# Transformer block: differential attention, state-space scan, gated convolutional feed-forward

A Trainium2 kernel in Tile, and a series of changes to it. Each change is traced through the code, then its result is given.

The kernel projects normalized tokens, runs differential attention on the tensor engine while the z projection and the state-space scan fill its gaps, and then mixes both results into `x1` and runs a gated feed-forward network. Every fp32 operand of a dense product is split into a high and a low part, and `mm3` adds three products in PSUM. The up projection works on 2 x 2 blocks with Winograd's seven products per `Unit`, and the last loop projects down each half of 512 tokens, which is normalized before it is stored. Several norms are generators (`rstd_steps`) that other loops advance step by step. Pools with a fixed number of slots per tag order the reuse of memory, and while `self.pin` is set the matmuls stay in program order.

## The inputs

The reference program's inputs, by name, type and shape:

~~~text
x: float32 [1, 1024, 1024]
c: float32 [1, 1024]
ctx: float32 [1, 256, 1024]
c_ctx: float32 [1024]
w_mod: float32 [1, 1024, 6144]
b_mod: float32 [1, 6144]
norm1_g: float32 [1, 1024]
w_in: float32 [1, 1024, 4128]
conv_w: float32 [1, 3, 1536]
conv_b: float32 [1, 1536]
a_log: float32 [1, 2, 16]
dt_bias: float32 [1, 2, 16]
d_skip: float32 [1, 2, 16]
ssd_norm_g: float32 [1, 1024]
lam_q1: float32 [1, 64]
lam_k1: float32 [1, 64]
lam_q2: float32 [1, 64]
lam_k2: float32 [1, 64]
subln_g: float32 [1, 128]
w_out: float32 [1, 1536, 1024]
norm2_g: float32 [1, 1024]
w_up: float32 [1, 1024, 5632]
ffn_conv_w: float32 [1, 3, 2816]
ffn_conv_b: float32 [1, 2816]
w_down: float32 [1, 2816, 1024]
final_g: float32 [1024]
~~~

## The kernel

This version passes the check below. Parts that the changes do not touch are left out, as marked.

~~~python
import math
from contextlib import ExitStack
import numpy as np
import concourse.bass as bass
import concourse.tile as tile
from concourse import mybir
F32 = mybir.dt.float32
F32R = mybir.dt.float32r
AF = mybir.ActivationFunctionType
ALU = mybir.AluOpType
AX = mybir.AxisListType
PSUM = bass.MemoryType.PSUM
DRAM = bass.MemoryType.DRAM
P = 128
D = 1024
KT = D // P
SEQ = 1024
CTX = 256
TOK = SEQ + CTX
NT = TOK // P
CT = CTX // P
NL = SEQ // P
NH = 16
HD = 64
INNER = 1024
NG = 2
NS = 128
DA_H = 4
QK = 64
VD = 128
FF = 2816
NJ = FF // P
EPS = 1e-6
LAM_INIT = 0.8 - 0.6 * math.exp(-0.3 * 0)
GRID_W = 64
A_FILL = 0.9
FIRST_GAP = 12.0
S_BUFS = 6
Y_STEP0 = 4
B_FILL = 1.0
U_X, U_B, U_C, U_Z, U_Q, U_K = 0, 8, 10, 12, 20, 24
def r32(ap):
    return ap.bitcast(F32)
class Prog:
    def __init__(self, tc, io, dbg=None):
        self.tc, self.nc, self.io, self.dbg = tc, tc.nc, io, dbg or {}
        self.pin = False
    def pool(self, es, name, bufs=1, side="left", space=None):
        kw = dict(name=name, bufs=bufs, reuse_waits="tile")
        if space is not None:
            kw["space"] = space
        if space is None:
            kw["side"] = side
        if space is DRAM:
            kw.pop("reuse_waits")
        return es.enter_context(self.tc.tile_pool(**kw))
    def stat_pool(self, es, name, bufs):
        p = self.pool(es, name, bufs, space=PSUM)
        return lambda n: p.tile([P, 512], F32, tag="st", name=n)
    def split(self, hi, lo, src, lo_eng=None):
        nc = self.nc
        nc.scalar.copy(hi, src)
        (lo_eng or nc.vector).tensor_tensor(out=lo, in0=src, in1=hi, op=ALU.subtract)
    def load_w(self, src, kt=KT, w=P, gain=None):
        nc, wp = self.nc, self.wp
        raw = wp.tile([P, kt, w], F32, tag="raw", bufs=self.w_raw, name="w_raw")
        hi = wp.tile([P, kt, w], F32R, tag="hi", bufs=self.w_split, name="w_hi")
        lo = wp.tile([P, kt, w], F32R, tag="lo", bufs=self.w_split, name="w_lo")
        nc.sync.dma_start(raw, src)
        if gain is not None:
            nc.gpsimd.tensor_tensor(out=raw, in0=raw, in1=gain.unsqueeze(2).broadcast_to([P, kt, w]), op=ALU.mult)
        self.split(hi, lo, raw, nc.gpsimd)
        return hi, lo
    def pe(self, ins):
        if self.pin:
            self.tc.keep_in_program_order(ins)
        return ins
    def mm(self, out, lhsT, rhs, start=True, stop=True):
        self.pe(self.nc.tensor.matmul(out, lhsT=lhsT, rhs=rhs, start=start, stop=stop))
    def mm3(self, out, lhs, rhs, first, last):
        self.mm(out, lhs[0], rhs[0], first, False)
        self.mm(out, lhs[1], rhs[0], False, False)
        self.mm(out, lhs[0], rhs[1], False, last)
    def dense(self, out, w, xhi, xlo, t0, n):
        kt = w[0].shape[1]
        for k in range(kt):
            self.mm3(out, (w[0][:, k, :], w[1][:, k, :]),
                     (xhi[:, k, t0:t0 + n], xlo[:, k, t0:t0 + n]), k == 0, k == kt - 1)
    def col_sums(self, sp, pp, src):
        *_, part = self.col_sum_steps(sp, pp, src, len(src))
        return part
    def col_sum_steps(self, sp, pp, src, n):
        nc = self.nc
        for i, s in enumerate(src):
            m = s.shape[-1]
            sq = sp.tile([P, 512], F32, name="sq", bufs=self.sq_bufs)
# ... lines 97 to 103 left out
        part = sp.tile([P, 512], F32, name="part", bufs=1)
        nc.scalar.copy(part[:, :m], ps[:, :m])
        yield part[:, :m]
    def col_rstd(self, sp, pp, part, n_feat, s0=None):
# ... lines 108 to 114 left out
        rs = sp.tile([P, 4, w], F32, name="rcol", bufs=2)
# ... lines 116 to 126 left out
    def bcast_cols(self, sp, pp, rs, h):
        nc = self.nc
        dg = sp.tile([P, 4, P], F32, name="dg", bufs=self.dg_bufs)
        nb = rs.shape[1]
        for b in range(nb):
            nc.vector.tensor_scalar_mul(dg[:, b, :], self.ident, rs[:, b, h:h + 1])
        ps = pp("bc_ps")
        ps = ps[:, :nb * P]
        self.mm(ps, self.ones, dg[:, :nb, :].rearrange("p b t -> p (b t)"))
        return ps
    def rstd_steps(self, sp, pp, src, n, n_feat, out=None):
        for part in self.col_sum_steps(sp, pp, src, n):
            yield
        rs = self.col_rstd(sp, pp, part, n_feat)
        yield
        bc = self.bcast_cols(sp, pp, rs, 0)
        if out is None:
            out = sp.tile([P, 512], F32, name="rs", bufs=2)
        out = out[:, :bc.shape[-1]]
        self.nc.scalar.copy(out, bc)
        yield out
    def token_rstd(self, sp, pp, src, n_feat):
        *_, out = self.rstd_steps(sp, pp, src, len(src), n_feat)
        return out
    def build(self):
        with ExitStack() as es:
            self.consts(es)
            hw, att, ssd = ExitStack(), ExitStack(), ExitStack()
            self.startup(hw)
            self.wp = self.pool(hw, "wp", side="right")
            with ExitStack() as e:
                self.inproj(e)
            e_pm, e_pa = ExitStack(), ExitStack()
            self.pm = self.pool(e_pm, "pm", 3, space=PSUM)
            self.pa = self.pool(e_pa, "pa", 2, space=PSUM)
            self.pin = True
            at = self.attention(att)
            z = self.zproj(hw)
            self.run(at, z, A_FILL, False)
            hw.close()
            sd = self.ssd(ssd)
            self.run(at, sd, B_FILL, True)
            self.pin = False
            att.close()
            e_pa.close()
            def ssd_rest():
                for _ in sd:
                    pass
                ssd.close()
            with ExitStack() as e:
                self.mixffn(e, ssd_rest, e_pm)
    def run(self, at, filler, fill, drain):
        debt = 0.0
        for tile_no, gap in at:
            debt += fill * gap
            while debt > 0:
                cost = next(filler, None)
                if cost is None:
                    if not drain:
                        return
                    break
                debt -= cost
    def consts(self, es):
        nc, io = self.nc, self.io
        cp = self.cp = self.pool(es, "cp")
        self.dp = self.pool(es, "dp", space=DRAM)
        self.w_raw, self.w_split = 2, 3
        self.sq_bufs = self.dg_bufs = 2
        def ld(name, shape, src=None, eng=None):
            t = cp.tile(shape, F32, name="c_" + name)
            (eng or nc.gpsimd).dma_start(t, io[name] if src is None else src)
            return t
        self.cc = cp.tile([P, KT, 2], F32, name="cc")
        nc.scalar.dma_start(self.cc[:, :, 0], io["c_col"])
        nc.scalar.dma_start(self.cc[:, :, 1], io["cctx_col"])
        self.masks = ld("masks", [P, 3, P], eng=nc.scalar)
        self.ident, self.tri_f, self.tri_b = (self.masks[:, i, :] for i in range(3))
        self.ones = cp.tile([P, P], F32, name="ones")
        nc.vector.memset(self.ones, 1.0)
        self.gsel = cp.tile([P, 4], F32, name="gsel")
        nc.vector.tensor_reduce(out=self.gsel, in_=self.ident.rearrange("p (g r) -> p g r", r=32), axis=AX.X, op=ALU.add)
        nc.vector.tensor_scalar_mul(self.gsel, self.gsel, 1.0 / 32)
        self.eps = cp.tile([P, 1], F32, name="eps")
        nc.vector.memset(self.eps, EPS)
        self.inv32 = cp.tile([P, 2], F32, name="inv32")
# ... lines 212 to 216 left out
        self.g2 = ld("g2", [P, KT])
        self.gf = ld("gf", [P, KT])
        self.gs = ld("gs", [P, KT])
        self.subg = ld("subg", [P, 1])
        self.fcw = ld("fcw", [P, 3, NJ])
        self.fcb = ld("fcb", [P, NJ])
        bc = lambda n: io[n].broadcast_to([P, 32])
        alog = ld("alog", [P, 32], bc("alog"))
        self.dtb = ld("dtb", [P, 32], bc("dtb"))
        dsk = ld("dskp", [P, 2, KT])
        lamv = cp.tile([P, 4, QK], F32, name="lamv")
# ... lines 228 to 231 left out
        self.aneg = cp.tile([P, 32], F32, name="aneg")
        nc.scalar.activation(self.aneg, alog, AF.Exp)
        nc.vector.tensor_scalar_mul(self.aneg, self.aneg, -1.0)
        self.dsum = cp.tile([P, KT], F32, name="dsum")
        nc.vector.tensor_add(self.dsum, dsk[:, 0, :], dsk[:, 1, :])
        self.subg8 = cp.tile([P, 1], F32, name="subg8")
        nc.vector.tensor_scalar_mul(self.subg8, self.subg, 1.0 - LAM_INIT)
        lj = cp.tile([P, 2, QK], F32, name="lj")
        ls = cp.tile([P, 2], F32, name="ls")
# ... lines 241 to 244 left out
        self.nlam = cp.tile([P, 1], F32, name="nlam")
        nc.vector.tensor_sub(self.nlam, ls[:, 1:2], ls[:, 0:1])
        nc.vector.tensor_scalar_add(self.nlam, self.nlam, -LAM_INIT)
        self.sc = cp.tile([P, KT, 2], F32, name="sc")
        nc.scalar.activation(self.sc, self.cc, AF.Silu)
        self.s0 = cp.tile([P, NL, DA_H], F32, name="s0")
        self.modc = cp.tile([P, 2, 16], F32, name="modc")
        self.modl = cp.tile([P, 32], F32, name="modl")
        self.amod = cp.tile([P, 2, KT], F32, name="amod")
        self.vd = self.dp.tile([DA_H, 2, P, NT, VD], F32R, name="vd")
        self.qd = self.dp.tile([2, 4, 2, 2, 32, SEQ], F32R, name="qd")
        self.kd = self.dp.tile([2, 4, 2, 2, 32, TOK], F32R, name="kd")
        self.xtok = self.dp.tile([NT, P, INNER], F32, name="xtok")
        self.btok = self.dp.tile([NT, P, NG * NS], F32, name="btok")
        self.bt = self.dp.tile([NG, P, SEQ], F32, name="bt")
        self.ct = self.dp.tile([NG, P, SEQ], F32, name="ct")
        self.xs = self.dp.tile([KT, P, SEQ], F32, name="xs")
        self.zt = self.dp.tile([KT, P, SEQ], F32, name="zt")
        self.gd = self.dp.tile([NL, NG, P, 8, P], F32, name="gd")
        self.hbd = self.dp.tile([NT, P, INNER], F32, name="hbd")
        self.yd = self.dp.tile([KT, P, SEQ], F32, name="yd")
        self.od = self.dp.tile([DA_H, P, SEQ], F32, name="od")
        self.x1d = self.dp.tile([KT, P, SEQ], F32, name="x1d")
        self.gf_d = self.dp.tile([NJ, P, SEQ], F32, name="gf_d")
        self.atd = self.dp.tile([2, P, P], F32, name="atd")
        self.ead = self.dp.tile([2, P, P], F32, name="ead")
    def startup(self, es):
        nc, io = self.nc, self.io
        self.hlp = self.pool(es, "hl", side="right")
        hl = self.hl = [self.hlp.tile([P, KT, SEQ], F32R, name=f"hl{i}") for i in range(2)]
        self.hc_es = ExitStack()
        hcp = self.pool(self.hc_es, "hc")
        hc = self.hc = [hcp.tile([P, KT, CTX], F32R, name=f"hc{i}") for i in range(2)]
        self.vw_es = ExitStack()
        self.vwp, self.vws = self.pool(self.vw_es, "vwp"), []
        with ExitStack() as e:
# ... lines 281 to 283 left out
            xc = sp.tile([P, KT, CTX], F32, bufs=1, name="xc")
            nc.sync.dma_start(xc, io["ctxT"])
            xl = sp.tile([P, KT, SEQ], F32, bufs=1, name="xl")
# ... lines 287 to 291 left out
            def mod(g):
                pm = pp.tile([P, 256], F32, name="pm")
                nc.vector.memset(pm, 0.0)
                for k in range(KT):
                    wm = sp.tile([P, D], F32, bufs=4, name="wm")
# ... lines 297 to 301 left out
                msb = sp.tile([P, 256], F32, bufs=1, name="msb")
                nc.vector.tensor_copy(msb, pm)
                pt = pp.tile([P, 2, P], F32, name="pt")
# ... lines 305 to 316 left out
            def normed(x, t0, n):
                rs = self.token_rstd(sp, p2, [x[:, k, t0:t0 + n] for k in range(KT)], D)
                for k in range(KT):
                    xs = x[:, k, t0:t0 + n]
                    (nc.gpsimd if k % 3 == 2 else nc.vector).tensor_tensor(out=xs, in0=xs, in1=rs, op=ALU.mult)
            def modulated(g):
                for v, x, (hi, lo), t0, n in parts:
                    for k in range(4 * g, 4 * g + 4):
                        xa = x[:, k, t0:t0 + n]
                        nc.vector.tensor_scalar(out=xa, in0=xa, scalar1=self.amod[:, v, k:k + 1],
                                                scalar2=self.modc[:, v, k:k + 1], op0=ALU.mult, op1=ALU.add)
                        self.split(hi[:, k, t0:t0 + n], lo[:, k, t0:t0 + n], xa, nc.gpsimd if k % 2 else nc.vector)
# ... lines 329 to 335 left out
    def load_v(self, half):
        nc = self.nc
        raw = self.vwp.tile([P, KT, 272], F32, name="vraw", bufs=1)
        w = [self.vwp.tile([P, KT, 272], F32R, name=f"vw{i}", bufs=2) for i in range(2)]
        nc.sync.dma_start(raw, self.io["wV"][half])
        self.split(w[0], w[1], raw, nc.gpsimd)
        self.vws.append(w)
        return w
    def mod_rest(self, mp, scb, c):
        nc = self.nc
        wt = mp.tile([P, D], F32, bufs=2, name="wt")
        nc.sync.dma_start(wt, self.io["wmB"][c])
        jk = mp.tile([P, D], F32, bufs=1, name="jk")
        nc.vector.scalar_tensor_tensor(out=jk, in0=wt, scalar=1.0, in1=scb, op0=ALU.mult, op1=ALU.mult,
                                       accum_out=self.modl[:, c:c + 1])
    def decay_prep(self, gp, c, g):
        nc = self.nc
        i, r0 = c + CT, c * NH + g * 8
        R = gp.tile([P, 2, 8, P], F32, name="R", bufs=2)
# ... lines 355 to 367 left out
    def inproj(self, es):
# ... lines 369 to 371 left out
        with ExitStack() as e:
            mod_i = iter(range(32))
            def unit(u, ctx=True):
                w = self.load_w(io["wU"][u])
                pl = pp.tile([P, SEQ], F32, tag="lat", name="lat")
                pc = None
                if ctx:
                    pc = pp.tile([P, 512], F32, tag="sm", name="pc")
                    self.dense(pc[:, :CTX], w, *hc, 0, CTX)
                for t in range(2):
                    self.dense(pl[:, t * 512:(t + 1) * 512], w, *hl, t * 512, 512)
                return pc, pl
            dtt = self.dtt = self.cp.tile([P, 2, NT, NH], F32, name="dtt")
            with ExitStack() as e2:
# ... lines 386 to 388 left out
                scb = mp.tile([P, D], F32, name="scb")
                nc.gpsimd.dma_start(scb, io["c_row"].broadcast_to([P, D]))
                nc.scalar.activation(scb, scb, AF.Silu)
                for half in range(2):
                    whi, wlo = self.vws[half] if half < len(self.vws) else self.load_v(half)
                    vst = [vw.tile([P, NT, 256], F32R, name=f"vst{i}") for i in range(2)]
                    for i in range(NT):
                        h = hc if i < CT else hl
                        t0 = (i if i < CT else i - CT) * P
                        pv = vps.tile([P, 512], F32, name="pv")
# ... lines 399 to 414 left out
            with ExitStack() as e2:
                rp = self.pool(e2, "rp", 2)
                cs = rp.tile([P, 2, SEQ], F32, bufs=1, name="cs")
                nc.sync.dma_start(cs, io["rope"])
                for pair in range(2):
                    for u0, ctx, dst in ((U_K, True, self.kd), (U_Q, False, self.qd)):
                        (ca, la), (cb, lb) = unit(u0 + 2 * pair, ctx), unit(u0 + 2 * pair + 1, ctx)
                        def put(ab, r, t0, n):
                            hi = rp.tile([P, 512], F32R, name="rhi", bufs=3)
                            lo = rp.tile([P, 512], F32R, name="rlo", bufs=3)
                            if ctx:
                                self.split(hi[:, :n], lo[:, :n], r)
                            else:
                                nc.scalar.mul(hi[:, :n], r, QK ** -0.5)
                                nc.vector.scalar_tensor_tensor(out=lo[:, :n], in0=r, scalar=QK ** -0.5, in1=hi[:, :n],
                                                               op0=ALU.mult, op1=ALU.subtract)
                            for s, t in ((0, hi), (1, lo)):
                                nc.sync.dma_start(r32(dst[pair, :, s, ab, :, t0:t0 + n]), r32(t[:, :n]))
# ... lines 433 to 436 left out
                        for t in range(2):
                            sl = slice(t * 512, (t + 1) * 512)
                            cos, sin = cs[:, 0, sl], cs[:, 1, sl]
                            tm = [rp.tile([P, 512], F32, name=f"tm{i}") for i in range(4)]
# ... lines 441 to 453 left out
            with ExitStack() as e2:
                cvp = self.pool(e2, "cv", 2)
                def to_tok(u, y):
                    st = cvp.tile([P, NT, P], F32, name="st")
                    for i0 in range(0, NT, 4):
                        n = min(4, NT - i0)
                        pt = pp.tile([P, 4, P], F32, tag="tr", name="ptr")
# ... lines 461 to 469 left out
                for u in range(12):
# ... lines 471 to 474 left out
                    y = cvp.tile([P, TOK], F32, bufs=4, name="y")
                    prev = (u, y) if ctx else None
                    for ps, o, n in ((pc, 0, CTX), (pl, CTX, SEQ)):
# ... lines 478 to 486 left out
                        th = cvp.tile([P, SEQ], F32, name="th")
# ... lines 488 to 492 left out
                    if u < U_B:
                        sk = cvp.tile([P, SEQ], F32, tag="th", name="sk")
# ... lines 495 to 497 left out
    def mod_finish(self):
        nc, cp = self.nc, self.cp
        nc.vector.tensor_add(self.modl, self.modl, self.bmod[:, 16:48])
        self.gate2, self.shift3, self.gate5 = self.modl[:, 0:8], self.modl[:, 8:16], self.modl[:, 24:32]
        self.a2 = cp.tile([P, KT], F32, name="a2")
        nc.vector.scalar_tensor_tensor(out=self.a2, in0=self.modl[:, 16:24], scalar=1.0, in1=self.g2,
                                       op0=ALU.add, op1=ALU.mult)
    def dt_prep(self, pp):
        nc, cp = self.nc, self.cp
        dt = self.dtt
        SH = [P, 2, NT, NH]
        bias = self.dtb.rearrange("p (d h) -> p d h", d=2).unsqueeze(2).broadcast_to(SH)
        an = self.aneg.rearrange("p (d h) -> p d h", d=2).unsqueeze(2).broadcast_to(SH)
        with ExitStack() as e:
            tp = self.pool(e, "dtp")
            t = [tp.tile(SH, F32, name=f"dt{i}") for i in range(4)]
# ... lines 514 to 528 left out
            self.acum = cp.tile(SH, F32, name="acum")
            da, acum, atot = t[0], self.acum, t[2]
            v.tensor_tensor(out=da, in0=dt, in1=an, op=ALU.mult)
            self.dte = cp.tile(SH, F32, name="dte")
            self.cd = cp.tile(SH, F32, name="cd")
            for d, tri in ((0, self.tri_f), (1, self.tri_b)):
                for lhs, o in ((tri, acum), (self.ones, atot)):
                    ps = pp.tile([P, 512], F32, tag="tr", name="psd")
                    nc.tensor.matmul(ps[:, :160], lhsT=lhs, rhs=da[:, d].rearrange("p t h -> p (t h)"), start=True, stop=True)
                    v.tensor_copy(o[:, d].rearrange("p t h -> p (t h)"), ps[:, :160])
                ps = pp.tile([P, 512], F32, tag="tr", name="psa")
                nc.tensor.matmul(ps[:, :P], lhsT=da[:, d, CT:, :].rearrange("p t h -> p (t h)"), rhs=tri, start=True, stop=True)
                row = tp.tile([P, 2, P], F32, name=f"row{d}")
# ... lines 542 to 549 left out
    def zproj(self, es):
        nc = self.nc
        zp = self.pool(es, "zp", 2, side="right")
        for u in range(KT):
            w = self.load_w(self.io["wU"][U_Z + u])
            for t in range(2):
                p = self.pm.tile([P, 512], F32, tag="mm", name="pz")
# ... lines 557 to 562 left out
                zo = zp.tile([P, 512], F32, name="zo")
# ... lines 564 to 567 left out
    def attention(self, es):
# ... lines 569 to 571 left out
        def load_head(h):
            pair, hh = divmod(h, 2)
            S, K = [], []
            for c in range(2):
                hc = 2 * hh + c
                s = ap.tile([P, SEQ], F32R, name="S")
                nc.sync.dma_start(r32(s), r32(self.qd[pair, hc].rearrange("a b r t -> (a b r) t")))
                k2 = []
                for part in range(2):
                    kt = ap.tile([P, TOK], F32R, name=f"K{part}")
# ... lines 582 to 587 left out
            for s in range(2):
                vt = ap.tile([P, NT, VD], F32R, name=f"V{s}")
# ... lines 590 to 592 left out
        def scores(n, c, st):
            h, qt = divmod(n, NL)
            S, K, _ = heads[h]
            sc = self.pa.tile([P, TOK], F32, tag="sc", name="sc", bufs=1)
            for o, w in ((0, 512), (512, 512), (1024, 256)):
                for i in range(2):
                    self.mm(sc[:, o:o + w], S[c][:, qt * P:(qt + 1) * P], K[c][i][:, o:o + w], i == 0, i == 1)
            et = ap.tile([P, TOK], F32, name="et", bufs=3)
            acc = self.s0[:, qt, h:h + 1] if c == 0 else st[:, 4:5]
            nc.vector.tensor_reduce(out=st[:, c:c + 1], in_=sc, axis=AX.X, op=ALU.max, negate=True)
            nc.scalar.activation(et, sc, AF.Exp, bias=st[:, c:c + 1], accum_out=acc)
            return et
        def weigh(n, st, ex):
            h, qt = divmod(n, NL)
            nc.vector.reciprocal(out=st[:, 5:6], in_=st[:, 4:5])
            nc.vector.scalar_tensor_tensor(out=st[:, 6:7], in0=st[:, 5:6], scalar=self.nlam[:, 0:1],
                                           in1=self.s0[:, qt, h:h + 1], op0=ALU.mult, op1=ALU.mult)
            nc.vector.scalar_tensor_tensor(out=ex[0], in0=ex[1], scalar=st[:, 6:7], in1=ex[0], op0=ALU.mult, op1=ALU.add)
            return ex[0]
        def transpose(n, w, wt, gi):
            m = 4 if gi < 2 else 2
            tr = self.pa.tile([P, 4, P], F32, tag="tr", name="tr")
            for i in range(m):
                kt = gi * 4 + i
                self.pe(nc.tensor.transpose(tr[:, i, :], w[:, kt * P:(kt + 1) * P], self.ident))
            qi = n % 2
            hi, lo = (t[:, :m, qi * P:(qi + 1) * P] for t in wt[gi])
            self.split(hi, lo, tr[:, :m, :])
        def values(n, wt):
            h, qt = divmod(n, NL)
            v = heads[h][2]
            po = self.pa.tile([P, 512], F32, tag="tr", name="po")
            for kt in range(NT):
                g, i = divmod(kt, 4)
                self.mm3(po[:, :256], (v[0][:, kt, :], v[1][:, kt, :]), (wt[g][0][:, i, :], wt[g][1][:, i, :]),
                         kt == 0, kt == NT - 1)
            oo = ap.tile([P, 256], F32, name="oo")
            nc.scalar.copy(oo, po[:, :256])
            nc.sync.dma_start(self.od[h][:, (qt - 1) * P:(qt + 1) * P], oo)
        n_all = DA_H * NL
        wt, done, prev = None, None, None
        for n in range(n_all + 2):
            if n < n_all:
# ... lines 636 to 639 left out
                st = ap.tile([P, 8], F32, name="stat", bufs=4)
# ... lines 641 to 653 left out
            if prev is not None:
                if m % 2 == 0:
                    wt = [[ap.tile([P, 4, 256], F32R, name=f"wt{s}", bufs=4) for s in range(2)] for _ in range(3)]
# ... lines 657 to 664 left out
    def ssd(self, es):
        nc = self.nc
        sp = self.pool(es, "sp", 2, side="right")
        def bc_h(t, d, i):
            return t[:, d, i, :].unsqueeze(2).broadcast_to([P, NH, HD])
        def load_tok(i):
            xt = sp.tile([P, INNER], F32, name="xt", bufs=3)
            nc.sync.dma_start(xt, self.xtok[i])
            bt = sp.tile([P, NG * NS], F32, name="btk", bufs=3)
            nc.sync.dma_start(bt, self.btok[i])
            return xt, bt
        def h3(t):
            return t.rearrange("p (h d) -> p h d", d=HD)
        def state_prep(d, i, xt):
            xw = sp.tile([P, INNER], F32, name="xw")
            nc.gpsimd.tensor_tensor(out=h3(xw), in0=h3(xt), in1=bc_h(self.dte, d, i), op=ALU.mult)
            return xw
        def state(d, i, prev, xw, bt):
            hn = sp.tile([P, INNER], F32, name="H0" if d == 0 else "hb")
            if prev is not None:
                nc.gpsimd.tensor_tensor(out=h3(hn), in0=h3(prev), in1=bc_h(self.cd, d, i), op=ALU.mult)
            for g in range(NG):
                sl = slice(g * 512, (g + 1) * 512)
                s = self.pm.tile([P, 512], F32, tag="mm", name="s")
# ... lines 689 to 694 left out
        def bwd(i):
            xt, bt = load_tok(i)
            xw = state_prep(1, i, xt)
            def go():
                self.Hb = state(1, i, self.Hb, xw, bt)
                if i != 1:
                    nc.sync.dma_start(self.hbd[{0: 9}.get(i, i - 1)], self.Hb)
                yield 3.4
            return go
        def fwd(i, tok):
            xt, bt = tok or load_tok(i)
            xw = state_prep(0, i, xt)
            def go():
                self.Hf = state(0, i, self.Hf, xw, bt)
                yield 3.4
            return go
        chunk = {}
        def main(c, g):
            i, cs, ks = c + CT, slice(c * P, (c + 1) * P), slice(4 * g, 4 * g + 4)
            if g == 0:
                tok = load_tok(i)
                hb = sp.tile([P, INNER], F32, name="hb")
                nc.sync.dma_start(hb, self.hbd[i])
                bl = sp.tile([P, NG, P], F32, name="bl")
                nc.sync.dma_start(bl, self.bt[:, :, cs].rearrange("g p t -> p g t"))
                cl = sp.tile([P, NG, P], F32, name="cl")
                nc.sync.dma_start(cl, self.ct[:, :, cs].rearrange("g p t -> p g t"))
                ea = sp.tile([P, 2, KT, P], F32, name="ea")
# ... lines 723 to 729 left out
            xsk = sp.tile([P, 4, P], F32, name="xsk")
            nc.sync.dma_start(xsk, self.xs[ks, :, cs].rearrange("k p t -> p k t"))
            zc = sp.tile([P, 4, P], F32, name="zc")
            nc.sync.dma_start(zc, self.zt[ks, :, cs].rearrange("k p t -> p k t"))
            G = sp.tile([P, 8, P], F32, name="G", bufs=3)
            nc.sync.dma_start(G, self.gd[c, g])
            def go():
                if g == 0:
                    ps = self.pm.tile([P, NG, P], F32, tag="mm", name="scs")
                    for gg in range(NG):
                        self.mm(ps[:, gg, :], bl[:, gg, :], cl[:, gg, :])
                    sc = sp.tile([P, NG, P], F32, name="sc")
# ... lines 742 to 747 left out
                for d, st in ((0, self.Hf), (1, hb)):
                    po = self.pm.tile([P, 4, P], F32, tag="mm", name="yo")
                    for q in range(4):
                        self.mm(po[:, q, :], st[:, (4 * g + q) * P:(4 * g + q + 1) * P], cl[:, g, :])
                    t = sp.tile([P, 4, P], F32, name=f"t{d}")
# ... lines 753 to 759 left out
                y = self.pm.tile([P, 4, P], F32, tag="mm", name="y")
# ... lines 761 to 764 left out
                yg = sp.tile([P, 4, P], F32, name="yg")
# ... lines 766 to 774 left out
        for c in range(NL):
            units += [(main, (c, 0)), (main, (c, 1))]
            if c < NL - 1:
                units.append((fwd, (c + CT, c)))
        ready = []
        for n in range(len(units) + 1):
            if n < len(units):
                f, a = units[n]
                if f is fwd and a[1] is not None:
                    a = (a[0], chunk[a[1]][0])
                ready.append(f(*a))
            if n >= 1:
                yield from ready.pop(0)()
    def mixffn(self, es, ssd_rest, e_pm):
        nc, io = self.nc, self.io
        sls = [slice(t * 512, (t + 1) * 512) for t in range(2)]
        e_o, e_p2, e_x1, e_mx, e_ysl, e_ysr, e_ffn, e_fin = (ExitStack() for _ in range(8))
        yop = self.pool(e_o, "yop", 2)
        op = self.pool(e_o, "mo", 2)
        self.wp, self.w_split = self.pool(e_o, "wo"), 2
        p2 = self.stat_pool(e_p2, "mop", 3)
        os = [[op.tile([P, 512], F32, tag="yl", name="o", bufs=2 * DA_H) for h in range(DA_H)] for t in range(2)]
        for t in range(2):
            for h in range(DA_H):
                nc.sync.dma_start(os[t][h], self.od[h][:, sls[t]])
        ssd_rest()
        x1 = self.pool(e_x1, "x1p", side="right").tile([P, KT, SEQ], F32, name="x1")
        yos = []
        for t in range(2):
            yo = [yop.tile([P, DA_H, 512], F32R, name=f"yo{i}") for i in range(2)]
            rc = self.col_rstd(op, p2, self.col_sums(op, p2, os[t]), VD, self.s0[:, 4 * t:4 * t + 4, :])
            for h, o in enumerate(os[t]):
                bc = self.bcast_cols(op, p2, rc, h)
                nc.vector.scalar_tensor_tensor(out=o, in0=o, scalar=self.subg8[:, 0:1], in1=bc,
                                               op0=ALU.mult, op1=ALU.mult)
                self.split(yo[0][:, h, :], yo[1][:, h, :], o)
            yos.append(yo)
        def y_parts(t, ys):
            for k in range(KT):
                y = sp.tile([P, 512], F32, name="yl", bufs=3)
                nc.sync.dma_start(y, self.yd[k][:, sls[t]])
                g = self.gs[:, k:k + 1]
                nc.scalar.mul(ys[0][:, k, :], y, g)
                nc.vector.scalar_tensor_tensor(out=ys[1][:, k, :], in0=y, scalar=g, in1=ys[0][:, k, :],
                                               op0=ALU.mult, op1=ALU.subtract)
                yield y
        def y_prep(t, pool, pp):
            ys = [pool.tile([P, KT, 512], F32R, name=f"ys{t}{i}") for i in range(2)]
            for rs in self.rstd_steps(sp, pp, y_parts(t, ys), KT, 4 * INNER):
                yield ys, rs
        def step(gen, n=1):
            r = None
            for _ in range(n):
                r = next(gen, r)
            return r
        self.pin = True
        sp = self.pool(e_mx, "mx", 2, side="right")
        self.sq_bufs, self.dg_bufs = 3, 1
        ysr = self.pool(e_ysr, "ysr", side="right")
        yp = y_prep(0, ysr, p2)
        for dt in range(KT):
            wa = self.load_w(io["wO"][dt][:, 8:12, :], kt=4)
            nc.sync.dma_start(x1[:, dt, :], io["xT"][:, dt, :])
            for t in range(2):
                p = self.pm.tile([P, 512], F32, tag="mm", name="pw")
                self.dense(p, wa, *yos[t], 0, 512)
                nc.vector.scalar_tensor_tensor(out=x1[:, dt, sls[t]], in0=p, scalar=self.gate2[:, dt:dt + 1],
                                               in1=x1[:, dt, sls[t]], op0=ALU.mult, op1=ALU.add)
                if 2 * dt + t >= Y_STEP0:
                    y0 = step(yp) or y0
        *_, y0 = [y0] + list(yp)
        e_o.close()
        e_p2.close()
        e_pm.close()
        pu = self.pool(es, "pu", 8, space=PSUM)
        st = bank = lambda name: pu.tile([P, 512], F32, tag="b", name=name)
        tpool = [self.pool(es, "tp0", 4)]
        wp = self.pool(es, "wu")
        def operand(t):
            return [tpool[t].tile([P, 4, 512], F32R, tag="T", name=f"T{i}") for i in range(2)]
        def raw_w(src):
            raw = wp.tile([P, KT, P], F32, name="wraw", bufs=4)
            raw = raw[:, :src.shape[1], :]
            nc.sync.dma_start(raw, src)
            return raw
        def parts(src, lo_eng=None):
            kt = src.shape[1]
            hi, lo = (wp.tile([P, 4, P], F32R, name=n, bufs=3)[:, :kt, :] for n in ("whi", "wlo"))
            self.split(hi, lo, src, lo_eng or nc.gpsimd)
            return hi, lo
        def product(out, w, T, first, last):
            kt = w[0].shape[1]
            for k in range(kt):
                self.mm3(out, (w[0][:, k, :], w[1][:, k, :]), (T[0][:, k, :], T[1][:, k, :]),
                         first and k == 0, last and k == kt - 1)
        yp = y_prep(1, self.pool(e_ysl, "ysl"), st)
        def mix(t, ysr, each, half=lambda: None):
            ys, rs = ysr
            for dt in range(KT):
                raw = raw_w(io["wO"][dt][:, 0:8, :])
                p = bank("pb")
                for c in range(2):
                    ks = slice(4 * c, 4 * c + 4)
                    product(p, parts(raw[:, ks, :]), [y[:, ks, :] for y in ys], c == 0, c == 1)
                    half()
                tmp = sp.tile([P, 512], F32, name="tmp")
                nc.vector.scalar_tensor_tensor(out=tmp, in0=p, scalar=self.gate2[:, dt:dt + 1], in1=rs,
                                               op0=ALU.mult, op1=ALU.mult)
                nc.vector.tensor_tensor(out=x1[:, dt, sls[t]], in0=x1[:, dt, sls[t]], in1=tmp, op=ALU.add)
                nc.sync.dma_start(self.x1d[dt][:, sls[t]], x1[:, dt, sls[t]])
                each(dt)
        def norm2(t, k, rs):
            xk = x1[:, k, sls[t]]
            nc.vector.scalar_tensor_tensor(out=xk, in0=xk, scalar=self.a2[:, k:k + 1], in1=rs,
                                           op0=ALU.mult, op1=ALU.mult)
            nc.scalar.activation(xk, xk, AF.Identity, bias=self.shift3[:, k:k + 1], scale=1.0)
        def split_t(T, k, src, eng):
            self.split(T[0][:, k, :], T[1][:, k, :], src, eng)
        rs1 = wp.tile([P, 512], F32, tag="S", name="rs", bufs=S_BUFS)
        n2 = [self.rstd_steps(sp, st, [x1[:, k, sls[t]] for k in range(KT)], KT, D, rs1 if t else None)
              for t in range(2)]
        got = {}
        def each0(dt):
            step(n2[0])
        def half0():
            got["y"] = step(yp) or got.get("y")
        def each1(dt):
            step(n2[1])
            if dt > 2:
                return
            rs = step(n2[0])
            if dt == 2:
                for T, k0 in ((B11, 0), (B21, 4)):
                    for k in range(4):
                        norm2(0, k0 + k, rs)
                        split_t(T, k, x1[:, k0 + k, sls[0]], nc.gpsimd if k % 2 else nc.vector)
        mix(0, y0, each0, half0)
        B11, B21 = operand(0), operand(0)
        mix(1, got["y"], each1)
        class Unit:
            def __init__(u, i0):
                u.A = [raw_w(io["wUp"][i0 + i]) for i in range(2)]
                u.b = [None] * 4
            def sub(u, i, half):
                return u.A[i][:, 4 * half:4 * half + 4, :]
            def sums(u, in0, in1, op):
                t = wp.tile([P, 4, P], F32, name="S", bufs=S_BUFS)
                nc.gpsimd.tensor_tensor(out=t, in0=in0, in1=in1, op=op)
                return t
            def mul(u, src, T, eng=None):
                ps = bank("pu")
                product(ps, parts(src, eng), T, True, True)
                return ps
            def p1(u):
                ps = u.mul(u.sub(0, 0), B11)
                u.X = wp.tile([P, 512], F32, name="X", bufs=2)
                nc.scalar.copy(u.X, ps)
            def p2(u):
                u.P2 = u.mul(u.sub(0, 1), B21)
            def add(u, name, in0, in1):
                o = vp.tile([P, 512], F32, name=name)
                nc.vector.tensor_tensor(out=o, in0=in0, in1=in1, op=ALU.add)
                return o
            def p356(u, which):
                if which == 3:
                    u.S1 = u.sums(u.sub(1, 0), u.sub(1, 1), ALU.add)
                    u.S2 = u.sums(u.S1, u.sub(0, 0), ALU.subtract)
                    u.P3 = u.mul(u.sums(u.sub(0, 1), u.S2, ALU.subtract), B22)
                elif which == 5:
                    u.P5 = u.mul(u.S1, T1, nc.vector)
                else:
                    u.P6 = u.mul(u.S2, T2)
            def rest(u, put):
                U2 = u.add("U2", u.P6, u.X)
                put(0, 0, u.P2, u.X)
                U4 = u.add("U4", u.P5, U2)
                U3 = u.add("U3", u.mul(u.sums(u.sub(0, 0), u.sub(1, 0), ALU.subtract), T3), U2)
                put(0, 1, u.P3, U4)
                put(1, 1, u.P5, U3)
                put(1, 0, u.mul(u.sub(1, 1), T4, nc.vector), U3)
        def put_gate(gt):
            def put(i, t, ps, sb):
                nc.vector.tensor_tensor(out=gt[:, i, sls[t]], in0=ps, in1=sb, op=ALU.add)
            return put
        def put_val(us):
            def put(i, t, ps, sb):
                v = vp.tile([P, 512], F32, name="v")
                nc.vector.tensor_tensor(out=v, in0=ps, in1=sb, op=ALU.add)
                o = us[i][:, sls[t]]
                nc.gpsimd.tensor_tensor(out=o, in0=o, in1=v, op=ALU.mult)
            return put
        def conv(j, gate):
            u = gp.tile([P, SEQ], F32, name="u", bufs=3)
            nc.scalar.activation(u, gate, AF.Identity, bias=self.fcb[:, j:j + 1], scale=self.fcw[:, 1, j:j + 1])
            nc.vector.scalar_tensor_tensor(out=u[:, 1:], in0=gate[:, :SEQ - 1], scalar=self.fcw[:, 0, j:j + 1],
                                           in1=u[:, 1:], op0=ALU.mult, op1=ALU.add)
            nc.vector.scalar_tensor_tensor(out=u[:, :SEQ - 1], in0=gate[:, 1:], scalar=self.fcw[:, 2, j:j + 1],
                                           in1=u[:, :SEQ - 1], op0=ALU.mult, op1=ALU.add)
            nc.scalar.activation(u, u, AF.Silu)
            return u
        first = Unit(NJ), Unit(0)
        first[0].p1()
        step(n2[1])
        first[0].p2()
        step(n2[1])
        first[1].p1()
        rs = step(n2[1])
        first[1].p2()
        e_ysl.close()
        e_ysr.close()
        e_mx.close()
        tpool.append(self.pool(es, "tp1", 10))
        T1, T2, T3, B22, T4 = (operand(1) for _ in range(5))
        b11, b12, b21, b22 = ([x1[:, k0 + k, sls[t]] for k in range(4)] for k0, t in ((0, 0), (0, 1), (4, 0), (4, 1)))
        v, g = nc.vector, nc.gpsimd
        for k in range(4):
            norm2(1, 4 + k, rs)
            split_t(B22, k, b22[k], g)
        for u in first:
            u.p356(3)
        for k in range(4):
            norm2(1, k, rs)
            v.tensor_tensor(out=b11[k], in0=b12[k], in1=b11[k], op=ALU.subtract)
            split_t(T1, k, b11[k], v)
        for u in first:
            u.p356(5)
        for k in range(4):
            v.tensor_tensor(out=b12[k], in0=b22[k], in1=b12[k], op=ALU.subtract)
            v.tensor_tensor(out=b22[k], in0=b22[k], in1=b11[k], op=ALU.subtract)
            split_t(T2, k, b22[k], v)
        for u in first:
            u.p356(6)
        for k in range(4):
# ... lines 1008 to 1010 left out
        e_x1.close()
        gp = self.pool(e_ffn, "gp", side="right")
        vp = self.pool(e_ffn, "vp", 2, side="right")
        for j in range(0, NJ, 2):
            gate, val = first if j == 0 else (Unit(NJ + j), Unit(j))
            gt = gp.tile([P, 2, SEQ], F32, name="gt")
            us = None
            for u in (gate, val):
                put = put_gate(gt) if u is gate else put_val(us)
                if j:
                    u.p1()
                    u.p2()
                    for p in (3, 5, 6):
                        u.p356(p)
                u.rest(put)
                if u is gate:
                    us = [conv(j + i, gt[:, i, :]) for i in range(2)]
            for i in range(2):
                nc.sync.dma_start(self.gf_d[j + i], us[i])
        e_ffn.close()
        fp = self.pool(e_fin, "fin", 2, side="right")
        self.sq_bufs = 2
        nblk = (NJ + 3) // 4
        xs = [[], []]
        fn = [self.rstd_steps(fp, st, iter(xs[t]), KT, D) for t in range(2)]
        def finish(t, rs):
            for k, x in enumerate(xs[t]):
                nc.vector.scalar_tensor_tensor(out=x, in0=x, scalar=self.gf[:, k:k + 1], in1=rs,
                                               op0=ALU.mult, op1=ALU.mult)
                nc.sync.dma_start(io["outT"][k][:, sls[t]], x)
        for t in range(2):
            gs = []
            for b in range(nblk):
                T = operand(0 if b < 2 else 1)
                for k in range(4 * b, min(4 * b + 4, NJ)):
                    f = wp.tile([P, 512], F32, tag="S", name="gst", bufs=S_BUFS)
                    load = nc.sync.dma_start(f, self.gf_d[k][:, sls[t]])
                    self.split(T[0][:, k - 4 * b, :], T[1][:, k - 4 * b, :], f)
                gs.append(T)
            for dt in range(KT):
                x = fp.tile([P, 512], F32, name="xf", bufs=12)
                with self.tc.issue_after(load.ins):
                    nc.sync.dma_start(x, self.x1d[dt][:, sls[t]])
                p = bank("pd")
                for b in range(nblk):
                    if b % 2 == 0:
                        raw = raw_w(io["wD"][dt][:, 4 * b:min(4 * b + 8, NJ), :])
                    w = raw[:, 4 * (b % 2):min(4 * (b % 2) + 4, NJ - 4 * b + 4 * (b % 2)), :]
                    product(p, parts(w), gs[b], b == 0, b == nblk - 1)
                    if b == 0 and dt:
                        step(fn[t])
                    if t and dt == 0 and b < 3:
                        rs = step(fn[0])
                        if b == 2:
                            finish(0, rs)
                nc.vector.scalar_tensor_tensor(out=x, in0=p, scalar=self.gate5[:, dt:dt + 1], in1=x,
                                               op0=ALU.mult, op1=ALU.add)
                xs[t].append(x)
            if t == 0:
                step(fn[0])
        *_, rs = fn[1]
        finish(1, rs)
        e_fin.close()
def _col(a, n):
    return np.ascontiguousarray(np.asarray(a).reshape(n, P).T)
def _units(w, cols):
    k = w.shape[0] // P
    return w.reshape(k, P, w.shape[1])[:, :, cols].transpose(1, 0, 2)
def _rope_tables():
    inv = np.power(np.float32(10000.0), -np.arange(0, 32, 2, dtype=np.float32) / np.float32(32)).astype(np.float32)
    row = np.repeat(np.arange(SEQ // GRID_W), GRID_W).astype(np.float32)
    col = np.tile(np.arange(GRID_W), SEQ // GRID_W).astype(np.float32)
    ang = np.concatenate([(row[:, None] * inv).T, (col[:, None] * inv).T])
    ang = np.tile(ang, (4, 1))
    return np.ascontiguousarray(np.stack([np.cos(ang), np.sin(ang)], axis=1).astype(np.float32))
def layouts(i):
    g = lambda n: np.asarray(i[n])
    w_in = g("w_in")[0]
    cols = []
    for base, n in ((1024, 8), (2048, 2), (2304, 2), (0, 8)):
        for u in range(n):
            cols.append(base + u * P + np.arange(P))
    for base in (2592, 3104):
        for pair in range(2):
            for half in range(2):
                c = [base + (2 * pair + hh) * 128 + m * 64 + ax * 32 + half * 16 + np.arange(16)
                     for hh in range(2) for m in range(2) for ax in range(2)]
                cols.append(np.concatenate(c))
    a = {}
    a["wU"] = np.stack([_units(w_in, c) for c in cols])
# ... lines 1101 to 1133 left out
def kernel(**inputs):
    import concourse.bacc as bacc
    from concourse.bass_utils import run_bass_kernel_spmd
    arrays = layouts(inputs)
    nc = bacc.Bacc("TRN2", target_bir_lowering=False, num_devices=1)
    io = {n: nc.dram_tensor(n, a.shape, mybir.dt.from_np(a.dtype), kind="ExternalInput").ap() for n, a in arrays.items()}
    io["outT"] = nc.dram_tensor("outT", (KT, P, SEQ), F32, kind="ExternalOutput").ap()
    with tile.TileContext(nc, schedule_with_timeline_sim=True) as tc:
        Prog(tc, io).build()
    r = run_bass_kernel_spmd(nc, [arrays], core_ids=[0])
    out = np.asarray(r.results[0]["outT"]).reshape(D, SEQ)
    return np.ascontiguousarray(out.T).reshape(1, SEQ, D)
~~~

## The check

Each version is built for the chip and then run in the instruction-level simulator with its race detector on. The run must end, and the outputs must be finite and agree with the reference within bounds. A version can fail by a data race (a PSUM bank conflict among them), a semaphore race, a deadlock, NaN or inf, wrong values, a read of memory that it has not written, or a refusal by the build. The simulator fills memory that was never written with NaN and refuses most reads of bytes that still belong to an earlier tile. Tile gives a tile its slot at its first write; tiles of one tag take their slots in the order in which the code first writes them, while other ready work may be reordered; a deadlock over slots is found when the kernel is built.

## Change 1, to the kernel above

~~~diff
--- before.py
+++ after.py
@@ -126,7 +126,7 @@
         return rs
     def bcast_cols(self, sp, pp, rs, h):
         nc = self.nc
-        dg = sp.tile([P, 4, P], F32, name="dg", bufs=self.dg_bufs)
+        dg = sp.tile([P, 4, P], F32, name="dg", bufs=1)
         nb = rs.shape[1]
         for b in range(nb):
             nc.vector.tensor_scalar_mul(dg[:, b, :], self.ident, rs[:, b, h:h + 1])
@@ -191,7 +191,7 @@
         cp = self.cp = self.pool(es, "cp")
         self.dp = self.pool(es, "dp", space=DRAM)
         self.w_raw, self.w_split = 2, 3
-        self.sq_bufs = self.dg_bufs = 2
+        self.sq_bufs = 2
         def ld(name, shape, src=None, eng=None):
             t = cp.tile(shape, F32, name="c_" + name)
             (eng or nc.gpsimd).dma_start(t, io[name] if src is None else src)
@@ -789,9 +789,9 @@
         nc, io = self.nc, self.io
         sls = [slice(t * 512, (t + 1) * 512) for t in range(2)]
         e_o, e_p2, e_x1, e_mx, e_ysl, e_ysr, e_ffn, e_fin = (ExitStack() for _ in range(8))
+        self.wp, self.w_split = self.pool(e_o, "wo"), 2
+        op = self.pool(e_o, "mo", 2)
         yop = self.pool(e_o, "yop", 2)
-        op = self.pool(e_o, "mo", 2)
-        self.wp, self.w_split = self.pool(e_o, "wo"), 2
         p2 = self.stat_pool(e_p2, "mop", 3)
         os = [[op.tile([P, 512], F32, tag="yl", name="o", bufs=2 * DA_H) for h in range(DA_H)] for t in range(2)]
         for t in range(2):
@@ -829,7 +829,7 @@
             return r
         self.pin = True
         sp = self.pool(e_mx, "mx", 2, side="right")
-        self.sq_bufs, self.dg_bufs = 3, 1
+        self.sq_bufs = 3
         ysr = self.pool(e_ysr, "ysr", side="right")
         yp = y_prep(0, ysr, p2)
         for dt in range(KT):
@@ -868,7 +868,7 @@
                 self.mm3(out, (w[0][:, k, :], w[1][:, k, :]), (T[0][:, k, :], T[1][:, k, :]),
                          first and k == 0, last and k == kt - 1)
         yp = y_prep(1, self.pool(e_ysl, "ysl"), st)
-        def mix(t, ysr, each, half=lambda: None):
+        def mix(t, ysr, each):
             ys, rs = ysr
             for dt in range(KT):
                 raw = raw_w(io["wO"][dt][:, 0:8, :])
@@ -876,7 +876,6 @@
                 for c in range(2):
                     ks = slice(4 * c, 4 * c + 4)
                     product(p, parts(raw[:, ks, :]), [y[:, ks, :] for y in ys], c == 0, c == 1)
-                    half()
                 tmp = sp.tile([P, 512], F32, name="tmp")
                 nc.vector.scalar_tensor_tensor(out=tmp, in0=p, scalar=self.gate2[:, dt:dt + 1], in1=rs,
                                                op0=ALU.mult, op1=ALU.mult)
@@ -896,8 +895,7 @@
         got = {}
         def each0(dt):
             step(n2[0])
-        def half0():
-            got["y"] = step(yp) or got.get("y")
+            got["y"] = step(yp, 2) or got.get("y")
         def each1(dt):
             step(n2[1])
             if dt > 2:
@@ -908,7 +906,7 @@
                     for k in range(4):
                         norm2(0, k0 + k, rs)
                         split_t(T, k, x1[:, k0 + k, sls[0]], nc.gpsimd if k % 2 else nc.vector)
-        mix(0, y0, each0, half0)
+        mix(0, y0, each0)
         B11, B21 = operand(0), operand(0)
         mix(1, got["y"], each1)
         class Unit:
~~~

The change gives `dg` one slot everywhere, reverses the order in which `wo`, `mo` and `yop` are opened, and advances `yp` by two steps per `dt` in `each0` rather than through `half0`. Two things are to be checked: whether each `dg` is released before the next `bcast_cols` on its pool needs the slot, and whether `got["y"]` holds the finished `rs` before `mix(1, ...)` uses it.

`bcast_cols` fills `dg` with `nb` calls of `tensor_scalar_mul` and reads it in one matmul of the same call; no later line reads it. With one slot, the next `dg` waits for that matmul, which itself waits for its own `dg`, a bank for `ps` and, while `self.pin` is set, the matmuls coded before it. Nothing coded behind it is needed, so the slot always returns. `wo`, `mo` and `yop` close together through `e_o`, so their order alters addresses, not values, and whatever reuses those bytes is coded after their last readers.

The kernel steps `n2[0]` eight times in `each0` and three times in `each1`, and hands the last value to `norm2`. So `out` is the eleventh and last yield of an eight-column `rstd_steps`, and `y_prep` forwards each yield once. Two requests per `dt` put the eleventh at the first request of `dt == 5`. The second finds the generator ended, and `next(gen, r)` returns the same pair. At `dt` 6 and 7 `step` returns `None`, so `or got.get("y")` keeps the finished pair for `mix(1, got["y"], each1)`.

Verdict: it passes the check.

Result: the version passed the check.

## Change 2, on top of change 1

~~~diff
--- before.py
+++ after.py
@@ -126,7 +126,7 @@
         return rs
     def bcast_cols(self, sp, pp, rs, h):
         nc = self.nc
-        dg = sp.tile([P, 4, P], F32, name="dg", bufs=1)
+        dg = sp.tile([P, 4, P], F32, name="dg", bufs=2)
         nb = rs.shape[1]
         for b in range(nb):
             nc.vector.tensor_scalar_mul(dg[:, b, :], self.ident, rs[:, b, h:h + 1])
@@ -829,7 +829,6 @@
             return r
         self.pin = True
         sp = self.pool(e_mx, "mx", 2, side="right")
-        self.sq_bufs = 3
         ysr = self.pool(e_ysr, "ysr", side="right")
         yp = y_prep(0, ysr, p2)
         for dt in range(KT):
@@ -890,7 +889,7 @@
         def split_t(T, k, src, eng):
             self.split(T[0][:, k, :], T[1][:, k, :], src, eng)
         rs1 = wp.tile([P, 512], F32, tag="S", name="rs", bufs=S_BUFS)
-        n2 = [self.rstd_steps(sp, st, [x1[:, k, sls[t]] for k in range(KT)], KT, D, rs1 if t else None)
+        n2 = [self.rstd_steps(sp, st, (x1[:, k, sls[t]] for k in range(KT)), KT, D, rs1 if t else None)
               for t in range(2)]
         got = {}
         def each0(dt):
~~~

The change gives `dg` two slots, leaves `sq_bufs` at 2 in `mx`, and hands the two `n2` generators generator expressions over `x1` instead of lists. Two things are to be checked: whether each `n2[t]` reads the columns of `x1` that belong to its own `t`, and whether two `sq` slots cover every square kept live while `yp`, `n2[0]` and `n2[1]` are interleaved.

The body `x1[:, k, sls[t]]` of the generator expression is evaluated when a column is pulled, and `t` belongs to the enclosing list comprehension. The first pull comes from `each0`, after that comprehension has ended with `t` equal to 1. Of the two uses of `t`, only `rs1 if t else None` is evaluated at the call. `n2[1]` therefore reads its own half, but `n2[0]` squares `x1[:, k, sls[1]]`, tokens 512 to 1023, which `mix(1, ...)` has not yet completed.

For `sq`, the name is bound afresh for each column and the sum is carried in `ps`, so two slots only make a square wait. They do not alter a value.

At `dt == 2` of `each1`, `norm2(0, k0 + k, rs)` multiplies tokens 0 to 511 by the reciprocal norms of other tokens, and `split_t` splits the result into `B11` and `B21`. All bytes involved are written and ordered, so no race or NaN arises. The feed-forward branch of the first 512 tokens is computed from wrongly scaled inputs, and the output values are wrong.

Verdict: it gives wrong values.

Result: the version gave wrong values.

~~~text
output 0 (1, 1024, 1024): relative error 3.091e-01 (under 2e-2 is asked for); farthest at (0, 127, 262): -349.0721435546875 for -1285.615234375
~~~

## Change 3, to the kernel above

~~~diff
--- before.py
+++ after.py
@@ -1031,15 +1031,8 @@
         fp = self.pool(e_fin, "fin", 2, side="right")
         self.sq_bufs = 2
         nblk = (NJ + 3) // 4
-        xs = [[], []]
-        fn = [self.rstd_steps(fp, st, iter(xs[t]), KT, D) for t in range(2)]
-        def finish(t, rs):
-            for k, x in enumerate(xs[t]):
-                nc.vector.scalar_tensor_tensor(out=x, in0=x, scalar=self.gf[:, k:k + 1], in1=rs,
-                                               op0=ALU.mult, op1=ALU.mult)
-                nc.sync.dma_start(io["outT"][k][:, sls[t]], x)
         for t in range(2):
-            gs = []
+            gs, xs = [], []
             for b in range(nblk):
                 T = operand(0 if b < 2 else 1)
                 for k in range(4 * b, min(4 * b + 4, NJ)):
@@ -1057,19 +1050,14 @@
                         raw = raw_w(io["wD"][dt][:, 4 * b:min(4 * b + 8, NJ), :])
                     w = raw[:, 4 * (b % 2):min(4 * (b % 2) + 4, NJ - 4 * b + 4 * (b % 2)), :]
                     product(p, parts(w), gs[b], b == 0, b == nblk - 1)
-                    if b == 0 and dt:
-                        step(fn[t])
-                    if t and dt == 0 and b < 3:
-                        rs = step(fn[0])
-                        if b == 2:
-                            finish(0, rs)
                 nc.vector.scalar_tensor_tensor(out=x, in0=p, scalar=self.gate5[:, dt:dt + 1], in1=x,
                                                op0=ALU.mult, op1=ALU.add)
-                xs[t].append(x)
-            if t == 0:
-                step(fn[0])
-        *_, rs = fn[1]
-        finish(1, rs)
+                xs.append(x)
+            rs = self.token_rstd(fp, st, xs, D)
+            for k, x in enumerate(xs):
+                nc.vector.scalar_tensor_tensor(out=x, in0=x, scalar=self.gf[:, k:k + 1], in1=rs,
+                                               op0=ALU.mult, op1=ALU.mult)
+                nc.sync.dma_start(io["outT"][k][:, sls[t]], x)
         e_fin.close()
 def _col(a, n):
     return np.ascontiguousarray(np.asarray(a).reshape(n, P).T)
~~~

The change normalizes and stores each half of the output with `token_rstd` right after its down projection, instead of spreading that work through `fn` and `finish`. Two things are to be checked: whether the twelve `xf` slots let the second half's tiles be written once the first half's are stored, and whether `token_rstd` gets its `sq` slots and `pu` banks under the pinned matmul order.

`fp` gives `xf` twelve slots. The first half takes eight, so `dt` 0 to 3 of the second half find four free and `dt` 4 to 7 need slots back. A slot returns when the store to `io["outT"]` has read the tile. That store needs the multiply by `rs`, and `rs` needs `token_rstd`. All of these are coded ahead of the second half and read no tile of the second half, so no release depends on a later tile.

`token_rstd` drains one `rstd_steps` over the eight entries of `xs`, so a single generator uses the two `sq` slots at a time. Its matmuls stand in the pinned order behind every product of its half and ahead of the next half's products. They wait for the `scalar_tensor_tensor` that writes each `x`, which needs earlier matmuls and the load of `x`. That same instruction is the last reader of each `pd` bank, so the eight `pu` banks come free for the statistics. The tensor engine idles there, but the same eight columns are summed and nothing circular arises.

Verdict: it passes the check.

Result: the version passed the check.

## Change 4, to the kernel above

~~~diff
--- before.py
+++ after.py
@@ -34,8 +34,10 @@
 LAM_INIT = 0.8 - 0.6 * math.exp(-0.3 * 0)
 GRID_W = 64
 A_FILL = 0.9
+N_EARLY = 1
 FIRST_GAP = 12.0
 S_BUFS = 6
+U_BUFS = 3
 Y_STEP0 = 4
 B_FILL = 1.0
 U_X, U_B, U_C, U_Z, U_Q, U_K = 0, 8, 10, 12, 20, 24
@@ -912,9 +914,11 @@
         B11, B21 = operand(0), operand(0)
         mix(1, got["y"], each1)
         class Unit:
-            def __init__(u, i0):
-                u.A = [raw_w(io["wUp"][i0 + i]) for i in range(2)]
-                u.b = [None] * 4
+            def __init__(u, i0, n=2):
+                u.i0, u.A, u.early = i0, [], False
+                u.load(n)
+            def load(u, n):
+                u.A += [raw_w(io["wUp"][u.i0 + len(u.A) + i]) for i in range(n)]
             def sub(u, i, half):
                 return u.A[i][:, 4 * half:4 * half + 4, :]
             def sums(u, in0, in1, op):
@@ -925,12 +929,15 @@
                 ps = bank("pu")
                 product(ps, parts(src, eng), T, True, True)
                 return ps
-            def p1(u):
+            def p1(u, keep=False):
                 ps = u.mul(u.sub(0, 0), B11)
-                u.X = wp.tile([P, 512], F32, name="X", bufs=2)
+                u.X = ep.tile([P, 512], F32, name="X1", bufs=N_EARLY) if keep else wp.tile([P, 512], F32, name="X", bufs=2)
                 nc.scalar.copy(u.X, ps)
-            def p2(u):
+            def p2(u, keep=False):
                 u.P2 = u.mul(u.sub(0, 1), B21)
+                if keep:
+                    ps, u.P2, u.early = u.P2, ep.tile([P, 512], F32, name="P2", bufs=N_EARLY), True
+                    nc.scalar.copy(u.P2, ps)
             def add(u, name, in0, in1):
                 o = vp.tile([P, 512], F32, name=name)
                 nc.vector.tensor_tensor(out=o, in0=in0, in1=in1, op=ALU.add)
@@ -964,7 +971,7 @@
                 nc.gpsimd.tensor_tensor(out=o, in0=o, in1=v, op=ALU.mult)
             return put
         def conv(j, gate):
-            u = gp.tile([P, SEQ], F32, name="u", bufs=3)
+            u = gp.tile([P, SEQ], F32, name="u", bufs=U_BUFS)
             nc.scalar.activation(u, gate, AF.Identity, bias=self.fcb[:, j:j + 1], scale=self.fcw[:, 1, j:j + 1])
             nc.vector.scalar_tensor_tensor(out=u[:, 1:], in0=gate[:, :SEQ - 1], scalar=self.fcw[:, 0, j:j + 1],
                                            in1=u[:, 1:], op0=ALU.mult, op1=ALU.add)
@@ -972,7 +979,8 @@
                                            in1=u[:, :SEQ - 1], op0=ALU.mult, op1=ALU.add)
             nc.scalar.activation(u, u, AF.Silu)
             return u
-        first = Unit(NJ), Unit(0)
+        early = [Unit(i0, 1) for i0 in (NJ + 2, 2)[:N_EARLY]]
+        first = Unit(NJ, 1), Unit(0, 1)
         first[0].p1()
         step(n2[1])
         first[0].p2()
@@ -981,6 +989,13 @@
         rs = step(n2[1])
         first[1].p2()
         e_ysl.close()
+        ep = self.pool(es, "ep")
+        for u in early:
+            u.p1(True)
+            u.p2(True)
+            u.A = []
+        for u in first:
+            u.load(1)
         e_ysr.close()
         e_mx.close()
         tpool.append(self.pool(es, "tp1", 10))
@@ -1012,14 +1027,17 @@
         gp = self.pool(e_ffn, "gp", side="right")
         vp = self.pool(e_ffn, "vp", 2, side="right")
         for j in range(0, NJ, 2):
-            gate, val = first if j == 0 else (Unit(NJ + j), Unit(j))
+            gate, val = first if j == 0 else early if j == 2 and N_EARLY == 2 else (Unit(NJ + j), Unit(j))
+            for u in (gate, val):
+                u.load(2 - len(u.A))
             gt = gp.tile([P, 2, SEQ], F32, name="gt")
             us = None
             for u in (gate, val):
                 put = put_gate(gt) if u is gate else put_val(us)
                 if j:
-                    u.p1()
-                    u.p2()
+                    if not u.early:
+                        u.p1()
+                        u.p2()
                     for p in (3, 5, 6):
                         u.p356(p)
                 u.rest(put)
~~~

The change lets a `Unit` load its blocks singly, and computes the first two products of one further unit early, copying them into a new pool `ep`. Two things are to be checked: whether the four `wraw` slots are released in the order in which `early` and `first` fill them, and whether `ep` fits in SBUF beside `tp1` and the other pools open with it.

`early` loads one block and `first` one block each, so three of the four `wraw` slots are taken. The products on these blocks use `B11` and `B21`, already filled in `each1`. The two later `u.load(1)` calls need two slots: one is free, and the other returns when `u.p2(True)` has split the early block. Both are coded after that call, so four blocks are held and none waits for a later one. At `j == 2` the test `N_EARLY == 2` is false, so fresh units load both blocks themselves, and `u.load(2 - len(u.A))` loads none.

Per partition, `ep` holds two 2 KB tiles, 4 KB. With `tp0` 32, `wu` 44 and `tp1` 80 that makes 160 KB. Adding `x1` gives 192, and adding `gp` and `vp` (36) in its place gives 196. The kernel already fits `tp0`, `wu`, `ysl`, `x1`, `ysr` and at least 24 KB of `mx`, 196 KB, at one time. `fin` takes 36 KB plus the small `col_rstd` tiles that `mx` also has, so it fits as well.

Verdict: it passes the check.

Result: the version passed the check.

## Change 5, on top of change 4

~~~diff
--- before.py
+++ after.py
@@ -34,9 +34,9 @@
 LAM_INIT = 0.8 - 0.6 * math.exp(-0.3 * 0)
 GRID_W = 64
 A_FILL = 0.9
-N_EARLY = 1
+N_EARLY = 2
 FIRST_GAP = 12.0
-S_BUFS = 6
+S_BUFS = 4
 U_BUFS = 3
 Y_STEP0 = 4
 B_FILL = 1.0
~~~

The change raises `N_EARLY` to 2, so both units of `j == 2` start early, and lowers `S_BUFS` to 4. Two things are to be checked: whether the four `wraw` slots serve `early` and `first` through their later `load` calls, and whether four `S` slots hold `rs1` and the sums live across `p356(3)`, `p356(5)` and `p356(6)` of both `first` units.

`early` and `first` load one block each, which fills the four `wraw` slots. After `u.p2(True)` the two early blocks are released, and the two `u.load(1)` calls of `first` take their slots. The loads at `j == 2` then need the blocks of `first` back, which happens once `first` has finished `rest`.

`for u in first: u.p356(3)` writes six sums in tag `S`: `S1`, `S2` and the operand of `P3`, for each unit. `rs1` leaves its slot once the `norm2(1, ...)` calls have read it, and these need no sum. The first unit's `P3` operand goes when it is split. But both `S1` stay for `p356(5)` and both `S2` for `p356(6)`, so four slots are full when the second unit's `P3` operand needs a fifth.

Each holder is released by a split that writes `whi`. Tiles of `whi` are first written in code order, and the one for the second unit's `P3` comes first, yet its source is the sum without a slot. The circle closes; `first` never ends, and the `wraw` loads and the next `gt` wait behind it.

Verdict: it deadlocks.

Result: the version deadlocked.

~~~text
DeadlockException: Deadlock detected!
Tile wraw_9213 (needed by I-9214, InstDMACopy from kernel.py::860) is waiting for a slot of tag 'wraw' (without tag= or offset=, a tile's tag is its name) of pool 'wu' (bufs=4); all of that tag's slots are held by wraw_8713, wraw_8715, wraw_8888, wraw_8890.
Tile S_8950 (needed by I-8951, InstTensorTensor from kernel.py::926) is waiting for a slot of tag 'S' (without tag= or offset=, a tile's tag is its name) of pool 'wu' (bufs=4); all of that tag's slots are held by S_8923, S_8925, S_8946, S_8948.
Tile gt_9221 (needed by I-9281, InstTensorTensor from kernel.py::964) is waiting for a slot of tag 'gt' (without tag= or offset=, a tile's tag is its name) of pool 'gp' (bufs=1); all of that tag's slots are held by gt_9100.
[cut]
~~~

## Change 6, on top of change 1

~~~diff
--- before.py
+++ after.py
@@ -126,7 +126,7 @@
         return rs
     def bcast_cols(self, sp, pp, rs, h):
         nc = self.nc
-        dg = sp.tile([P, 4, P], F32, name="dg", bufs=1)
+        dg = sp.tile([P, 4, P], F32, name="dg", bufs=2)
         nb = rs.shape[1]
         for b in range(nb):
             nc.vector.tensor_scalar_mul(dg[:, b, :], self.ident, rs[:, b, h:h + 1])
@@ -829,7 +829,6 @@
             return r
         self.pin = True
         sp = self.pool(e_mx, "mx", 2, side="right")
-        self.sq_bufs = 3
         ysr = self.pool(e_ysr, "ysr", side="right")
         yp = y_prep(0, ysr, p2)
         for dt in range(KT):
~~~

The change gives `dg` two slots in every pool and drops the line that raised `sq_bufs` to 3 for the pool `mx`. Two things are to be checked: whether two `sq` slots suffice for the squares that `yp`, `n2[0]` and `n2[1]` keep live while their steps alternate, and whether the pools `mx` and `fin` still fit with the second `dg` slot.

`rstd_steps` has eleven yields, as `each0` and `each1` show for `n2[0]`: three are `part`, the step after `col_rstd` and `out`, which leaves eight for the eight columns. `yp` spends its column steps at `dt` 0 to 3 of `mix(0, ...)` and `n2[0]` at `dt` 0 to 7, so `yp` is past its squares and `n2[0]` has written its last one when `n2[1]` starts in `each1`. `sq` is bound afresh in each turn of the column loop, and what outlives a turn is the sum in `ps`. Alternating generators therefore hold at most one unread square each, and since no more than two of them hold one at a time here, two slots serve, as they do in `mo` and `fin`.

A `dg` and a `sq` are 2 KB per partition each. In `mx` one `sq` goes and one `dg` comes, so the size stays. `fin` grows to `xf` 24, `sq` 4, `part` 2, `dg` 4 and `rs` 4, 38 KB. With `tp0` 32, `wu` 44 and `tp1` 80 that is 194 KB. While `ysl` is open, `tp0`, `wu`, `ysl`, `x1`, `ysr` and `mx` (24) already take 196 KB. Both pools add the same `col_rstd` tiles, so `fin` fits.

Verdict: it passes the check.

Result: the version passed the check.

## Change 7, to the kernel above

~~~diff
--- before.py
+++ after.py
@@ -34,8 +34,10 @@
 LAM_INIT = 0.8 - 0.6 * math.exp(-0.3 * 0)
 GRID_W = 64
 A_FILL = 0.9
+N_EARLY = 2
 FIRST_GAP = 12.0
-S_BUFS = 6
+S_BUFS = 4
+U_BUFS = 3
 Y_STEP0 = 4
 B_FILL = 1.0
 U_X, U_B, U_C, U_Z, U_Q, U_K = 0, 8, 10, 12, 20, 24
@@ -912,9 +914,11 @@
         B11, B21 = operand(0), operand(0)
         mix(1, got["y"], each1)
         class Unit:
-            def __init__(u, i0):
-                u.A = [raw_w(io["wUp"][i0 + i]) for i in range(2)]
-                u.b = [None] * 4
+            def __init__(u, i0, n=2):
+                u.i0, u.A, u.early = i0, [], False
+                u.load(n)
+            def load(u, n):
+                u.A += [raw_w(io["wUp"][u.i0 + len(u.A) + i]) for i in range(n)]
             def sub(u, i, half):
                 return u.A[i][:, 4 * half:4 * half + 4, :]
             def sums(u, in0, in1, op):
@@ -964,7 +968,7 @@
                 nc.gpsimd.tensor_tensor(out=o, in0=o, in1=v, op=ALU.mult)
             return put
         def conv(j, gate):
-            u = gp.tile([P, SEQ], F32, name="u", bufs=3)
+            u = gp.tile([P, SEQ], F32, name="u", bufs=U_BUFS)
             nc.scalar.activation(u, gate, AF.Identity, bias=self.fcb[:, j:j + 1], scale=self.fcw[:, 1, j:j + 1])
             nc.vector.scalar_tensor_tensor(out=u[:, 1:], in0=gate[:, :SEQ - 1], scalar=self.fcw[:, 0, j:j + 1],
                                            in1=u[:, 1:], op0=ALU.mult, op1=ALU.add)
~~~

The change moves the weight loading of `Unit` into a `load` method, names the slot count `U_BUFS`, adds a constant `N_EARLY` that no line uses yet, and sets `S_BUFS` to 4. Two things are to be checked: whether `load` leaves in `u.A` the same two `wUp` blocks as before, and whether four `S` slots cover `rs1` and the sums that both `first` units keep live from `p356(3)` to `p356(6)`.

`u.A` starts empty and `load(2)` evaluates `u.i0 + len(u.A) + i` before the list grows, so the indices are `i0` and `i0 + 1`, the same two `wUp` blocks. No printed line reads the dropped `u.b`. `first` thus holds all four `wraw` slots until its `rest` calls.

`S_BUFS` is now 4. In `p356(3)` each unit writes `S1`, `S2` and a third sum, the operand of `P3`. `rs1` gives up its slot after the `norm2(1, ...)` calls, which depend on no sum. The first unit's third sum is split and released. Its `S1` is still to be read in `p356(5)` and its `S2` in `p356(6)`; the second unit adds its own `S1` and `S2`. Four of four slots are held, and the second unit's third sum has none.

To release any holder, `parts` must write a later `whi`. That tag is written in code order, and the `whi` of the second unit's `P3` stands first and needs the missing sum. No `S` slot can return, and the loads of the `j == 2` units wait for `wraw` behind it.

Verdict: it deadlocks.

Result: the version deadlocked.

~~~text
DeadlockException: Deadlock detected!
Tile wraw_9130 (needed by I-9131, InstDMACopy from kernel.py::860) is waiting for a slot of tag 'wraw' (without tag= or offset=, a tile's tag is its name) of pool 'wu' (bufs=4); all of that tag's slots are held by wraw_8709, wraw_8711, wraw_8713, wraw_8715.
Tile S_8867 (needed by I-8868, InstTensorTensor from kernel.py::926) is waiting for a slot of tag 'S' (without tag= or offset=, a tile's tag is its name) of pool 'wu' (bufs=4); all of that tag's slots are held by S_8840, S_8842, S_8863, S_8865.
If the tiles on a line above must be live at the same time, raise bufs= for their tag or give some of them another tag.
  line 1145, in kernel: with tile.TileContext(nc, schedule_with_timeline_sim=True) as tc:
~~~
